# A change to a kernel

A Trainium2 kernel in raw Bass. Each change is traced through the code before it is run; then its result is given, and at the end why.

## The inputs

From the reference program:

~~~python
D_MODEL = 1024
BATCH = 1
SEQ = 512
DEPTH = 1
DEC_BATCH = 8
DEC_SEQ = 4
PAST_LEN = 2048
PAGE_SIZE = 128
SSD_HEADS = 8
SSD_HEAD_DIM = 64
SSD_INNER = SSD_HEADS * SSD_HEAD_DIM
SSD_GROUPS = 2
SSD_STATE = 128
SSD_CONV = 4
SSD_CHUNK = 128
CONV_DIM = SSD_INNER + 2 * SSD_GROUPS * SSD_STATE
ATT_HEADS = 8
ATT_HEAD_DIM = 64
ATT_INNER = ATT_HEADS * ATT_HEAD_DIM
IDX_HEADS = 8
IDX_DIM = 64
TOPK_MAX = 256
Q_BLOCK = 128
N_BUCKETS = 32
MAX_DISTANCE = 128
MEM_TOKENS = 256
MEM_HEADS = 4
MEM_HEAD_DIM = 128
MEM_INNER = MEM_HEADS * MEM_HEAD_DIM
PEER_HEADS = 8
PEER_KEYS = 128
PEER_EXPERTS = PEER_KEYS * PEER_KEYS
PEER_HALF = 128
PEER_QDIM = 2 * PEER_HALF
PEER_TOPK = 16
PEER_BLOCK = 128
MIX_WIDTH = SSD_INNER + ATT_INNER
IN_SPLITS = (SSD_INNER, CONV_DIM, SSD_HEADS, ATT_INNER, ATT_INNER, ATT_INNER, IDX_HEADS * IDX_DIM, IDX_DIM, IDX_HEADS)
IN_COLS = sum(IN_SPLITS)
ALPHA = (2.0 * DEPTH) ** 0.25
BETA = (8.0 * DEPTH) ** -0.25
LN_EPS = 1e-5
~~~

The reference program's inputs, by name, type and shape:

~~~text
x_prompt: float32 [1, 512, 1024]
mem_prompt: float32 [1, 256, 1024]
x_sample: float32 [8, 4, 1024]
cache_k: float32 [161, 128, 8, 64]
cache_v: float32 [161, 128, 8, 64]
cache_kidx: float32 [161, 128, 64]
cache_mem_k: float32 [8, 256, 4, 128]
cache_mem_v: float32 [8, 256, 4, 128]
state_ssm: float32 [8, 8, 64, 128]
state_conv: float32 [8, 3, 1024]
page_table: int32 [8, 16]
w_in: float32 [1024, 3664]
conv_w: float32 [4, 1024]
conv_b: float32 [1024]
dt_bias: float32 [8]
a_log: float32 [8]
d_skip: float32 [8]
ssd_norm_w: float32 [512]
rel_bias: float32 [32, 8]
w_out: float32 [1024, 1024]
ln1_g: float32 [1024]
ln1_b: float32 [1024]
w_cq: float32 [1024, 512]
w_ck: float32 [1024, 512]
w_cv: float32 [1024, 512]
w_co: float32 [512, 1024]
ln2_g: float32 [1024]
ln2_b: float32 [1024]
peer_wq: float32 [1024, 2048]
peer_subkeys: float32 [8, 2, 128, 128]
peer_u: float32 [16384, 1024]
peer_v: float32 [16384, 1024]
ln3_g: float32 [1024]
ln3_b: float32 [1024]
~~~

## The kernel

This version passes the check below. Parts that the changes do not touch are left out, as marked.

~~~python
from contextlib import ExitStack
import numpy as np
import concourse.bass as bass
from concourse import mybir
F32 = mybir.dt.float32
F32R = mybir.dt.float32r
I32 = mybir.dt.int32
U32 = mybir.dt.uint32
ALU = mybir.AluOpType
ACT = mybir.ActivationFunctionType
AX_X = mybir.AxisListType.X
P = 128
D = 1024
KD = D // P
SEQ, NB, TS = 512, 8, 4
NS = NB * TS
NT = SEQ + NS
HALF = NT // 2
NTILE = SEQ // P + 1
STILE = NTILE - 1
H, HD = 8, 64
CONV = 1024
NPAGE, PAGE = 16, 128
PAST = NPAGE * PAGE
NKEY = PAST + NS
NBUCKET = 32
MH, MD, MEM = 4, 128, 256
PH, NKEYS, TOPK = 8, 128, 16
ALPHA = 2.0 ** 0.25
EPS = 1e-5
NOT_SELECTED = -1e30
NOT_CAUSAL = -2e38
PICKED = -3e38
OFF_Z, OFF_XBC, OFF_DT, OFF_Q, OFF_K, OFF_V, OFF_QI, OFF_KI, OFF_WI = (
    0, 512, 1536, 1544, 2056, 2568, 3080, 3592, 3656)
B_XBC, B_Q, B_K, B_QI, B_KI, NBLK = 0, 8, 12, 16, 20, 21
S_DT, S_KI, S_WI, NSMALL = 0, 8, 72, 80
VEC = {}
_at = 0
for _name, _n in (("ssd_norm_w", 512), ("dt_bias", H), ("a_log", H), ("d_skip", H), ("bias_far", H)):
    VEC[_name] = (_at, _n)
    _at += _n
NVEC = _at
def rows(t):
    return P if t < STILE else NS
def cols(t):
    return slice(t * P, t * P + rows(t))
class Link:
    def __init__(self, eng, own):
        self.eng, self.own, self.count = eng, own, {}
    def count_up(self, ins, sem):
        self.count[id(sem)] = self.count.get(id(sem), 0) + 1
        ins.then_inc(sem, 1)
    def __call__(self, ins, sem=None):
        sem = self.own if sem is None else sem
        self.count_up(ins, sem)
        self.eng.wait_ge(sem, self.count[id(sem)])
class Ctx:
    def __init__(self, nc, A):
        self.nc, self.A = nc, A
        self.stack, self.sems = ExitStack(), []
        self.psum = self.stack.enter_context(nc.psum_tensor("psum", [P, 8, 512], F32))
        self.bank = [self.psum[:, i] for i in range(8)]
    def pair(self, i):
        return self.psum[:, 2 * i:2 * i + 2, 0:HALF]
    def keep(self, stack, name, shape, side="left"):
        return stack.enter_context(self.nc.sbuf_tensor(name, shape, F32, side=side))
    def sem(self, name, software_dma=False):
        s = self.nc.alloc_semaphore(name)
        if not software_dma:
            self.sems.append(s)
        return s
    def reset_semaphores(self):
        spans = []
        for num in sorted(s.num for s in self.sems):
            if spans and spans[-1][1] == num:
                spans[-1][1] = num + 1
            else:
                spans.append([num, num + 1])
        with self.nc.Block() as block:
            @block.gpsimd
            def _(pool):
                for lo, hi in spans:
                    pool.sem_clear(range(lo, hi))
        for s in self.sems:
            self.nc.release_semaphore(s)
        self.sems = []
def stage_project(c):
    nc, A, bank = c.nc, c.A, c.bank
    RING = 4
    with ExitStack() as es:
        def sb(name, shape, dt=F32):
            return es.enter_context(nc.sbuf_tensor(name, shape, dt))
        xT = sb("xT", [P, KD, NT])
        wblk = sb("wblk", [P, RING, KD, P])
        wrow = sb("wrow", [P, 2, KD, 512])
        wsmall = sb("wsmall", [P, KD, NSMALL])
        krow = sb("krow", [P, 2, NTILE, P])
        crow = sb("crow", [NS + 3, CONV])
        x_in, small_in, state_in = c.sem("x_in"), c.sem("wsmall_in"), c.sem("state_conv_in")
# ... lines 101 to 106 stand in the diff
        NROW = 3 * NTILE
        with nc.Block() as block:
            @block.sync
            def _(sp):
                sp.dma_start(xT[:], A["xT"]).then_inc(x_in, 16)
                for j in range(NBLK):
                    if j >= RING:
                        sp.wait_ge(blk_mm, j - RING + 1)
                    sp.dma_start(wblk[:, j % RING], A["w_blk"][j]).then_inc(blk_in[j % RING], 16)
                    if j == 2:
                        sp.dma_start(c.convin_s[:, :, :, 0:3], A["state_convT"]).then_inc(state_in, 16)
                for i in range(2):
                    sp.dma_start(wrow[:, i], A["w_row"][i]).then_inc(row_in[i], 16)
                sp.dma_start(wsmall[:], A["w_small"]).then_inc(small_in, 16)
                sp.wait_ge(state_in, 16)
            @block.tensor
            def _(pe):
                pe.wait_ge(x_in, 16)
                for j in range(NBLK):
# ... lines 126 to 150 stand in the diff
                        pe.wait_ge(row_in[i], 16)
                    else:
                        pe.wait_ge(small_in, 16)
# ... lines 154 to 160 stand in the diff
                        width = 512 if i < 2 else NSMALL
                        for k in range(KD):
                            last = nc.tensor.matmul(bank[n % 4][0:rows(t), 0:width], xT[:, k, cols(t)],
                                                    w[:, k, 0:width], start=k == 0, stop=k == KD - 1)
                        last.then_inc(row_mm, 1)
                        n += 1
            @block.scalar
# ... lines 168 to 185 stand in the diff
                        act.wait_ge(row_mm, n + 1)
                        dst = (c.z, c.v, c.small)[i]
                        nc.scalar.activation(dst[0:rows(t), t], bank[n % 4][0:rows(t), 0:dst.shape[2]],
                                             ACT.Copy).then_inc(row_ev, 1)
                        n += 1
# ... lines 191 to 223 stand in the diff
                pool.wait_ge(blk_dve, B_Q)
                pool.dma_start(A["conv_p"][0], crow[0:3, :]).then_inc(store, 16)
# ... lines 226 to 232 stand in the diff
                    pool.dma_start(A["k_s"][:, o:o + P], krow[0:NS, j % 2, STILE]).then_inc(kst[j % 2], 16)
                pool.wait_ge(row_ev, NROW)
                pool.dma_start(A["v_p"].rearrange("(t p) n -> p t n", p=P), c.v[:, 0:STILE]).then_inc(store, 16)
                pool.dma_start(A["v_s"], c.v[0:NS, STILE]).then_inc(store, 16)
                pool.dma_start(A["kidx_p"].rearrange("(t p) n -> p t n", p=P),
                               c.small[:, 0:STILE, S_KI:S_KI + HD]).then_inc(store, 16)
                pool.dma_start(A["kidx_s"], c.small[0:NS, STILE, S_KI:S_KI + HD]).then_inc(store, 16)
                pool.wait_ge(store, 16 * (1 + NB + 4))
                pool.wait_ge(kst[0], 64)
                pool.wait_ge(kst[1], 64)
def stage_ssd(c):
    nc, A, bank = c.nc, c.A, c.bank
    with ExitStack() as es:
        def sb(name, shape, dt=F32):
            return es.enter_context(nc.sbuf_tensor(name, shape, dt))
        convw, convb = sb("convw", [P, KD, 4]), sb("convb", [P, KD])
        acc = sb("conv_acc", [P, 2, NT])
        xbcT = sb("xbcT", [P, KD, NT])
        xsN, BN = sb("xsN", [P, 512]), sb("BN", [P, 256])
        dtN, aN = sb("dtN", [P, NTILE, H]), sb("aN", [P, NTILE, H])
        negA = sb("negA", [P, H])
        u, w1, w2 = sb("sp_u", [P, NTILE, H]), sb("sp_1", [P, NTILE, H]), sb("sp_2", [P, NTILE, H])
        aexp = sb("aexp", [P, H, P])
        seg, M = sb("seg", [P, H, P]), sb("Mdecay", [P, H, P])
        Sm = sb("Smask", [P, 2, P])
        acum, last_, dte, ea, edl = (sb(n, [P, H]) for n in ("acum", "alast", "dte", "ea", "edl"))
        xd, xdd, y, t1 = (sb(n, [P, 512]) for n in ("xd", "xdd", "yssd", "yt"))
        hT = sb("stateT", [P, 512])
        rms = sb("rms", [P, 4])
        CTm = sb("CTm", [P, 2, NB, NS])
        stT = sb("stT", [P, NB, 512])
        stN = sb("stN", [P, NB, 4, P])
        aexp64 = sb("aexp64", [NS, H, HD])
        xddm = sb("xddm", [NS, NB, 512])
        eD = sb("eD", [P, 4, NB])
        ssmo = sb("ssmo", [P, 4, P])
        conv_in, st_in = c.sem("ssd_in"), c.sem("state_in")
        conv_done, xbc_ready = c.sem("conv_done"), c.sem("xbc_ready")
        d_own, a_own = c.sem("ssd_dve"), c.sem("ssd_act")
        names = ("dt_pre", "dt_e", "tr_mm", "tr_ev", "a_ready", "cum_mm", "seg_pre", "decay", "ea_pre", "ea_done",
                 "m_ready", "y_mm", "y_done", "sz_done", "rms_pre", "rms_sqrt", "yn_ready", "ynT_mm", "ynT_ev",
                 "xdd_ready", "st_mm", "h_ready", "ho_mm", "ho_ev", "ns_mm", "ns_ev", "eD_mm", "eD_done", "ctm")
        s = {n: c.sem("ssd_" + n) for n in names}
        store = c.sem("ssd_store")
        vec = lambda name, n=P: c.vecs[0:n, VEC[name][0]:VEC[name][0] + VEC[name][1]]
        def by_head(ap, n, width=HD):
            return ap.unsqueeze(2).to_broadcast([n, H, width])
        with nc.Block() as block:
            @block.sync
            def _(sp):
                sp.dma_start(convw[:], A["conv_w"]).then_inc(conv_in, 16)
                sp.dma_start(convb[:], A["conv_b"]).then_inc(conv_in, 16)
                sp.dma_start(stT[:], A["state_ssmT"]).then_inc(st_in, 16)
                sp.dma_start(stN[:], A["state_ssm"]).then_inc(st_in, 16)
                sp.wait_ge(s["ho_ev"], 1)
                sp.dma_start(A["ssm_p"].rearrange("(k p) n -> p k n", p=P), ssmo[:]).then_inc(store, 16)
                sp.wait_ge(s["ns_ev"], NB)
                sp.dma_start(A["ssm_s"].rearrange("b (k p) n -> p b k n", p=P), stN[:]).then_inc(store, 16)
                sp.wait_ge(store, 32)
            @block.tensor
            def _(pe):
                pe.wait_ge(xbc_ready, 2 * KD)
                for t in range(NTILE):
                    n = rows(t)
                    sample = t == STILE
                    tri = c.tri if not sample else c.triS
                    if t:
                        pe.wait_ge(s["ynT_ev"], t)
                        pe.wait_ge(s["y_done"], t)
                        pe.wait_ge(s["h_ready"], t)
                    for k in range(6):
                        dst = bank[0][0:n, k * P:(k + 1) * P] if k < 4 else bank[1][0:n, (k - 4) * P:(k - 3) * P]
                        ins = nc.tensor.transpose(dst, xbcT[:, k, cols(t)], c.ident[:])
                    ins.then_inc(s["tr_mm"], 1)
                    pe.wait_ge(s["a_ready"], t + 1)
                    nc.tensor.matmul(bank[2][0:n, 0:H], tri[0:n, 0:n], aN[0:n, t], start=True, stop=True)
                    nc.tensor.matmul(bank[2][0:n, H:2 * H], c.ones[0:n, 0:n] if not sample else c.onesS[:],
                                     aN[0:n, t], start=True, stop=True)
                    for h in range(H):
                        nc.tensor.matmul(bank[3 + h // 4][0:n, (h % 4) * n:(h % 4 + 1) * n], aexp[0:n, h, 0:n],
                                         tri[0:n, 0:n], start=True, stop=True)
                    for g in range(2):
                        ins = nc.tensor.matmul(bank[5][0:n, g * n:(g + 1) * n], xbcT[:, 4 + g, cols(t)],
                                               xbcT[:, 6 + g, cols(t)], start=True, stop=True)
# ... lines 317 to 329 left out
                    elif t:
                        for g in range(2):
                            ins = nc.tensor.matmul(bank[7][0:n, g * 256:(g + 1) * 256], xbcT[:, 6 + g, cols(t)],
# ... lines 333 to 341 left out
                    for k in range(4):
                        ins = nc.tensor.transpose(bank[1][:, k * n:(k + 1) * n], y[0:n, k * P:(k + 1) * P],
                                                  c.ident[0:n, 0:n])
                    ins.then_inc(s["ynT_mm"], 1)
                pe.wait_ge(s["h_ready"], STILE)
                for k in range(4):
                    ins = nc.tensor.transpose(bank[3][:, k * P:(k + 1) * P], hT[:, k * P:(k + 1) * P], c.ident[:])
# ... lines 349 to 363 left out
            def _(act):
# ... lines 365 to 368 left out
                for k in range(KD):
# ... lines 370 to 372 left out
                    nc.scalar.activation(xbcT[:, k, SEQ:NT], acc[:, k % 2, SEQ:NT], ACT.Silu,
# ... lines 374 to 377 left out
                for t in range(NTILE):
# ... lines 379 to 387 left out
                    nc.scalar.activation(c.mixedT[:, 0:4, cols(t)],
                                         bank[1][:, 0:4 * n].rearrange("p (k n) -> p k n", k=4),
                                         ACT.Copy).then_inc(s["ynT_ev"], 1)
                act.wait_ge(s["ho_mm"], 1)
                nc.scalar.activation(ssmo[:], bank[3][:].rearrange("p (k n) -> p k n", k=4),
                                     ACT.Copy).then_inc(s["ho_ev"], 1)
# ... lines 394 to 397 left out
            def _(dve):
# ... lines 399 to 405 left out
                for t in range(NTILE):
                    n = rows(t)
                    link(V.tensor_scalar(w1[0:n, t], dtN[0:n, t], -1.0, None, ALU.mult))
                    link(V.tensor_tensor(w1[0:n, t], w1[0:n, t], dtN[0:n, t], ALU.min),
                         s["dt_pre"] if t == STILE else None)
# ... lines 411 to 427 left out
                for k in range(KD):
# ... lines 429 to 431 left out
                    as_ = acc[:, k % 2, SEQ:NT].rearrange("p (b t) -> p b t", b=NB)
                    for tap in range(4):
                        w = convw[:, k, tap:tap + 1]
                        sem = conv_done if tap == 3 else None
                        xp, xs = c.convin_p[:, k, tap:tap + SEQ], c.convin_s[:, k, :, tap:tap + TS]
# ... lines 437 to 443 left out
                for g in range(2):
                    link(V.tensor_tensor(CTm[:, g], xbcT[:, 6 + g, SEQ:NT].unsqueeze(1).to_broadcast([P, NB, NS]),
                                         c.bcol[:], ALU.mult), s["ctm"] if g else None)
                for t in range(NTILE):
                    n = rows(t)
                    sample = t == STILE
# ... lines 450 to 505 left out
                link(V.tensor_copy(aexp64[:], by_head(aN[0:NS, STILE], NS)))
# ... lines 507 to 516 left out
def stage_dsa_prompt(c):
    nc, A, bank = c.nc, c.A, c.bank
# ... lines 519 to 521 left out
    with ExitStack() as es:
# ... lines 523 to 544 left out
        with nc.Block() as block:
# ... lines 546 to 556 left out
            def _(pe):
# ... lines 558 to 565 left out
                def scores(t):
                    nk = (t + 1) * P
                    for h in range(H):
# ... lines 569 to 572 left out
                        nc.tensor.matmul(bank[h % 2][:, 0:nk], c.qiT[lo:lo + HD, h // 2, cols(t)],
                                         c.kiT[lo:lo + HD, 0:nk], start=True, stop=True).then_inc(s["idx_mm"], 1)
                def attend(t):
                    nk = (t + 1) * P
                    def tail(h):
# ... lines 578 to 581 left out
                        for k in range(t + 1):
                            ins = nc.tensor.transpose(bank[4 + h % 2][:, k * P:(k + 1) * P],
                                                      E[:, h % 2, k * P:(k + 1) * P], c.ident[:])
# ... lines 585 to 590 left out
                    for h in range(H):
# ... lines 592 to 595 left out
                        nc.tensor.matmul(bank[2 + h % 2][:, 0:nk], c.qT[lo:lo + HD, h // 2, cols(t)],
                                         c.kT[lo:lo + HD, h // 2, 0:nk], start=True, stop=True).then_inc(s["qk_mm"], 1)
# ... lines 598 to 605 left out
                    for k in range(4):
                        ins = nc.tensor.transpose(bank[7][:, k * P:(k + 1) * P], o[:, k * P:(k + 1) * P], c.ident[:])
# ... lines 608 to 614 left out
            def _(act):
# ... lines 616 to 624 left out
                def attend(t):
                    nk = (t + 1) * P
                    for h in range(H):
# ... lines 628 to 636 left out
                        nc.scalar.activation(PT[:, h % 2, 0:t + 1], bank[4 + h % 2][:, 0:nk].rearrange(
                            "p (k q) -> p k q", q=P), ACT.Copy).then_inc(s["pt"], 1)
                    act.wait_ge(s["attT_mm"], t + 1)
                    nc.scalar.activation(c.mixedT[:, 4:8, cols(t)], bank[7][:].rearrange("p (k q) -> p k q", k=4),
                                         ACT.Copy).then_inc(s["attT"], 1)
# ... lines 642 to 712 left out
def stage_dsa_sample(c):
    nc, A, bank = c.nc, c.A, c.bank
    HT = H * TS
    HB = NB // 2
    NKC = PAST // 512
    topk = min(256, (PAST + TS) // 4)
    UP = 512 // PAGE
    RING = 6
    with ExitStack() as es:
# ... lines 722 to 746 left out
        ring = sb("kvring", [P, RING, UP * 512])
# ... lines 748 to 755 left out
        kv_in = [c.sem(f"kv_in{i}") for i in range(RING)]
# ... lines 757 to 760 left out
        with nc.Block() as block:
            @block.sync
            def _(sp):
                for dst, src in ((relb, "rel_bias"), (oh, "bucket_past"), (ohn, "bucket_new"),
                                 (exp_rows, "expand_rows"), (hmask, "head_mask"), (omask, "out_mask"),
                                 (tsel, "t_sel"), (tsum, "t_sum"), (wmask, "w_mask")):
                    sp.dma_start(dst[:], A[src]).then_inc(s["c_in"], 16)
# ... lines 768 to 779 left out
                for g in range(2):
                    for src in (A["kT_pages"], A["v_pages"]):
                        for at in range(g * HB * NPAGE, (g + 1) * HB * NPAGE, UP):
                            if n >= RING:
                                sp.wait_ge(kv_used, n - RING + 1)
                            for j in range(UP):
                                page = sp.value_load(pt[0:1, at + j:at + j + 1], min_val=0,
                                                     max_val=src.shape[0] - 1)
                                sp.dma_start(ring[:, n % RING, j * 512:(j + 1) * 512],
                                             src[bass.ds(page, 1)].rearrange("a p n -> p (a n)")
                                             ).then_inc(kv_in[n % RING], 16)
                            n += 1
            @block.gpsimd
            def _(pool):
                pool.dma_start(odd[:], c.qiT[HD:P, :, SEQ:NT]).then_inc(s["odd_in"], 16)
                pool.wait_ge(s["odd_in"], 16)
            @block.scalar
            def _(act):
# ... lines 798 to 806 left out
                for q in range(NKC + 1):
                    w = 512 if q < NKC else NS
                    src = bank[q] if q < NKC else bank[7]
                    if q == 0:
                        act.wait_ge(s["sel_mm"], NB)
                    nc.scalar.activation(sc[:, q * 512:q * 512 + w], src[0:NS, 0:w], ACT.Copy
                                         ).then_inc(s["sc_ready"], 1)
                for g in range(2):
# ... lines 815 to 821 left out
                    for q in range(5):
# ... lines 823 to 825 left out
                        if q < 4:
                            nc.scalar.activation(PT[:, 4 * q:4 * q + 4],
                                                 bank[5 + q % 2][:].rearrange("p (k r) -> p k r", k=4),
                                                 ACT.Copy).then_inc(s["pt"], 1)
                        else:
                            nc.scalar.activation(PT[0:NS, NPAGE], bank[5 + q % 2][0:NS, 0:P], ACT.Copy
                                                 ).then_inc(s["pt"], 1)
                    act.wait_ge(s["ot_mm"], HB * (g + 1))
                    nc.scalar.activation(c.mixedT[:, 4:8, SEQ + HB * TS * g:SEQ + HB * TS * (g + 1)],
                                         bank[7][:, 128:128 + 4 * HB * TS].rearrange("p (k r) -> p k r", k=4),
                                         ACT.Copy).then_inc(s["ot"], 1)
            @block.tensor
            def _(pe):
# ... lines 839 to 843 left out
                for b in range(NB):
                    pe.wait_ge(s[f"ki_in{b % 2}"], 16 * NPAGE * (b // 2 + 1))
                    lhsT = qiS[:, b].rearrange("d h t -> d (h t)")
                    for q in range(NKC + 1):
# ... lines 848 to 850 left out
                        elif b:
                            pe.wait_ge(s["relu"], b * (NKC + 1))
                        w, rhs = (512, kiS[:, b % 2, q * 512:(q + 1) * 512]) if q < NKC else (
                            NS, c.kiT[0:HD, SEQ:NT])
# ... lines 855 to 862 left out
                for g in range(2):
# ... lines 864 to 877 left out
                    for b in range(HB):
                        for q in range(NKC):
                            n = unit(g, 0, b, q)
                            pe.wait_ge(kv_in[n % RING], 16 * UP * (n // RING + 1))
                            kk = ring[:, n % RING].rearrange("p (j k n) -> p k j n", j=UP, k=4)
# ... lines 883 to 886 left out
                        for k in range(4):
                            ins = nc.tensor.matmul(bank[NKC][:, 0:NS], Q[:, b, k], c.kT[:, k, SEQ:NT], start=False,
# ... lines 889 to 891 left out
                    for q in range(5):
                        if q >= 2:
                            pe.wait_ge(s["pt"], 5 * g + q - 1)
                        for k in range(4 * q, min(4 * q + 4, NPAGE + 1)):
                            m = P if k < NPAGE else NS
                            ins = nc.tensor.transpose(bank[5 + q % 2][0:m, (k % 4) * P:(k % 4 + 1) * P],
                                                      Pm[:, k * P:k * P + m], c.ident[:])
# ... lines 899 to 907 left out
                    for b in range(HB):
# ... lines 909 to 911 left out
                        for q in range(NKC):
                            n = unit(g, 1, b, q)
                            pe.wait_ge(kv_in[n % RING], 16 * UP * (n // RING + 1))
                            for j in range(UP):
                                ins = nc.tensor.matmul(bank[5 + b % 2][0:HT, :],
                                                       PT[:, q * UP + j, b * HT:(b + 1) * HT],
                                                       ring[:, n % RING, j * 512:(j + 1) * 512],
                                                       start=q == 0 and j == 0, stop=False)
                            ins.then_inc(kv_used, 1)
                        nc.tensor.matmul(bank[5 + b % 2][0:HT, :], PT[0:NS, NPAGE, b * HT:(b + 1) * HT],
                                         c.v[0:NS, STILE], start=False, stop=True).then_inc(s["pv_mm"], 1)
# ... lines 923 to 928 left out
            def _(dve):
# ... lines 930 to 934 left out
                for k in range(4):
                    link(V.tensor_copy(qi[:, 0, k], c.qiT[0:HD, k, SEQ:NT].rearrange("d (b t) -> d b t", b=NB)))
                    link(V.tensor_copy(qi[:, 1, k], odd[:, k].rearrange("d (b t) -> d b t", b=NB)),
                         s["q_ready"] if k == 3 else None)
                link(V.tensor_tensor(wx[:], c.small[0:NS, STILE, S_WI:S_WI + H].unsqueeze(2).to_broadcast([NS, H, TS]),
# ... lines 940 to 956 left out
                for g in range(2):
# ... lines 958 to 960 left out
                    for b in range(HB):
                        own = Q[:, b, :, b * HT:(b + 1) * HT].rearrange("p k (h t) -> p k h t", t=TS)
                        at = SEQ + (g * HB + b) * TS
                        for k in range(4):
                            link(V.tensor_tensor(own[:, k],
                                                 c.qT[:, k, at:at + TS].unsqueeze(1).to_broadcast([P, H, TS]),
# ... lines 967 to 994 left out
def stage_mix(c):
    nc, A, bank = c.nc, c.A, c.bank
    with ExitStack() as es:
# ... lines 998 to 1006 left out
        with nc.Block() as block:
            @block.sync
            def _(sp):
                sp.dma_start(w[:], A["w_out"]).then_inc(s["in"], 16)
                sp.dma_start(x[:, 0:STILE], A["x_rows"][0:SEQ].rearrange("(t p) n -> p t n", p=P)).then_inc(s["in"], 16)
                sp.dma_start(x[0:NS, STILE], A["x_rows"][SEQ:NT]).then_inc(s["in"], 16)
                sp.dma_start(gb[:], A["ln1"].to_broadcast([P, 2, D])).then_inc(s["in"], 16)
            @block.tensor
            def _(pe):
                pe.wait_ge(s["in"], 64)
                def trans(t):
# ... lines 1018 to 1021 left out
                    for k in range(KD):
                        ins = nc.tensor.transpose(bank[4 + k // 4][:, (k % 4) * n:(k % 4 + 1) * n],
                                                  c.h[0:n, t, k * P:(k + 1) * P], c.ident[0:n, 0:n])
                    ins.then_inc(s["tr_mm"], 1)
                for t in range(NTILE):
                    if t >= 2:
                        pe.wait_ge(s["res"], t - 1)
                    for q in range(2):
                        for k in range(KD):
                            ins = nc.tensor.matmul(bank[2 * (t % 2) + q][0:rows(t), :], c.mixedT[:, k, cols(t)],
# ... lines 1032 to 1035 left out
                trans(STILE)
            @block.scalar
            def _(act):
                for t in range(NTILE):
# ... lines 1040 to 1043 left out
                    nc.scalar.activation(c.hT[:, 0:4, cols(t)], bank[4][:, 0:4 * n].rearrange("p (k n) -> p k n", k=4),
                                         ACT.Copy)
                    nc.scalar.activation(c.hT[:, 4:8, cols(t)], bank[5][:, 0:4 * n].rearrange("p (k n) -> p k n", k=4),
                                         ACT.Copy).then_inc(s["tr"], 1)
# ... lines 1048 to 1062 left out
def stage_memory(c):
    nc, A, bank = c.nc, c.A, c.bank
    with ExitStack() as es:
# ... lines 1066 to 1073 left out
        q = sb("q_mem", [P, MH, NT])
# ... lines 1075 to 1088 left out
        with nc.Block() as block:
            @block.sync
            def _(sp):
                for dst, src in ((memT, "memT"), (wck, "w_ck"), (wcv, "w_cv"), (wcq, "w_cq"), (wco, "w_co")):
                    sp.dma_start(dst[:], A[src]).then_inc(s["in"], 16)
# ... lines 1094 to 1109 left out
            def _(pe):
# ... lines 1111 to 1122 left out
                for h in range(MH):
# ... lines 1124 to 1128 left out
                    for k in range(KD):
                        ins = nc.tensor.matmul(bank[2 + h % 2][:, 0:NS], wcq[:, k, h * P:(h + 1) * P],
                                               c.hT[:, k, SEQ:NT], start=k == 0, stop=k == KD - 1)
# ... lines 1132 to 1134 left out
                for t in range(NTILE):
                    n = rows(t)
                    sample = t == STILE
                    if not sample:
                        for h in range(MH):
                            ins = nc.tensor.matmul(bank[h // 2][:, (h % 2) * MEM:(h % 2 + 1) * MEM], q[:, h, cols(t)],
# ... lines 1141 to 1153 left out
                    for h in range(MH):
                        for m in range(2):
                            ins = nc.tensor.transpose(bank[2 + m][:, h * n:(h + 1) * n],
                                                      Pm[0:n, h, m * P:(m + 1) * P], c.ident[0:n, 0:n])
# ... lines 1158 to 1182 left out
                    for k in range(KD):
                        ins = nc.tensor.transpose(bank[(4, 7)[k // 4]][:, (k % 4) * n:(k % 4 + 1) * n],
                                                  c.h[0:n, t, k * P:(k + 1) * P], c.ident[0:n, 0:n])
# ... lines 1186 to 1188 left out
            def _(act):
                act.wait_ge(s["kv_mm"], 4 + MH)
                for h in range(MH):
                    nc.scalar.activation(mkT[:, h], bank[4 + h // 2][:, (h % 2) * MEM:(h % 2 + 1) * MEM],
                                         ACT.Copy).then_inc(s["kv_ev"], 1)
                for h in range(MH):
                    act.wait_ge(s["q_mm"], h + 1)
                    nc.scalar.activation(q[:, h, 0:SEQ], bank[h % 2][:], ACT.Copy)
                    nc.scalar.activation(q[:, h, SEQ:NT], bank[2 + h % 2][:, 0:NS], ACT.Copy).then_inc(s["q_ev"], 1)
                for t in range(NTILE):
                    n = rows(t)
                    act.wait_ge(s["max"], t + 1)
                    for h in range(MH):
                        src = bank[h // 2][:, (h % 2) * MEM:(h % 2 + 1) * MEM] if t < STILE else \
                            bank[h if h < 2 else h + 4][0:NS, 0:MEM]
                        nc.scalar.activation(Pm[0:n, h], src, ACT.Exp, bias=mx[0:n, h:h + 1], scale=SCALE,
                                             accum_out=den[0:n, h:h + 1]).then_inc(s["exp"], 1)
                    act.wait_ge(s["trp_mm"], t + 1)
                    for m in range(2):
                        nc.scalar.activation(PT[:, :, m, 0:n], bank[2 + m][:, 0:MH * n].rearrange(
                            "p (h n) -> p h n", h=MH), ACT.Copy).then_inc(s["pt"], 1)
                    act.wait_ge(s["o_mm"], t + 1)
                    nc.scalar.activation(oT[:, :, 0:n], bank[4][:, 0:MH * n].rearrange("p (h n) -> p h n", h=MH),
                                         ACT.Copy).then_inc(s["oT"], 1)
# ... lines 1213 to 1215 left out
                    nc.scalar.activation(c.hT[:, 0:4, cols(t)], bank[4][:, 0:4 * n].rearrange("p (k n) -> p k n", k=4),
                                         ACT.Copy)
                    nc.scalar.activation(c.hT[:, 4:8, cols(t)], bank[7][:, 0:4 * n].rearrange("p (k n) -> p k n", k=4),
                                         ACT.Copy).then_inc(s["tr"], 1)
            @block.vector
            def _(dve):
# ... lines 1222 to 1228 left out
                for h in range(MH):
                    link(V.tensor_tensor(qm[:, h], q[:, h, SEQ:NT].unsqueeze(1).to_broadcast([P, NB, NS]), c.bcol[:],
                                         ALU.mult), s["qm"] if h == MH - 1 else None)
                for t in range(NTILE):
                    n = rows(t)
                    dve.wait_ge(s["log_mm"], t + 1)
                    if t < STILE:
# ... lines 1236 to 1252 left out
def stage_route(c):
    nc, A, bank = c.nc, c.A, c.bank
    NJ = 2 * PH
    RING = 3
    with ExitStack() as es:
        def sb(name, shape, dt=F32):
            return es.enter_context(nc.sbuf_tensor(name, shape, dt))
        wq = sb("wq", [P, RING, KD, P])
        sk = sb("subkeys", [P, NJ, NKEYS])
        qp = sb("qp", [P, 2, NT])
        S = sb("S", [P, NTILE, NJ * NKEYS])
# ... lines 1264 to 1275 left out
        wq_in = [c.sem(f"wq_in{i}") for i in range(RING)]
# ... lines 1277 to 1280 left out
        with nc.Block() as block:
            @block.sync
            def _(sp):
                sp.dma_start(sk[:], A["subkeysT"]).then_inc(sk_in, 16)
                for j in range(NJ):
                    if j >= RING:
                        sp.wait_ge(q_mm, j - RING + 1)
                    sp.dma_start(wq[:, j % RING], A["wq_blk"][j]).then_inc(wq_in[j % RING], 16)
            @block.tensor
            def _(pe):
                pe.sem_inc(res_mm, 1)
                pe.wait_ge(sk_in, 16)
                def scores(j):
# ... lines 1294 to 1296 left out
                    for t in range(NTILE):
                        dst = bank[4 + j % 2][:, t * P:(t + 1) * P] if t < STILE else bank[6 + j % 2][0:NS, 0:P]
                        ins = nc.tensor.matmul(dst, qp[:, j % 2, cols(t)], sk[:, j], start=True, stop=True)
                    ins.then_inc(s_mm, 1)
                for j in range(NJ):
                    pe.wait_ge(wq_in[j % RING], 16 * (j // RING + 1))
                    if j >= 2:
                        pe.wait_ge(q_ev, j - 1)
                    for q in range(2):
                        for k in range(KD):
                            ins = nc.tensor.matmul(c.pair(j % 2)[:, q], wq[:, j % RING, k],
                                                   c.hT[:, k, q * HALF:(q + 1) * HALF],
# ... lines 1309 to 1313 left out
                for t in range(NTILE):
# ... lines 1315 to 1319 left out
                    for q in range(3):
                        ins = nc.tensor.transpose(bank[0][:, q * P:(q + 1) * P], res[:, q], c.ident[:])
                    ins.then_inc(res_mm, 1)
            @block.scalar
            def _(act):
                def scores(j):
# ... lines 1326 to 1328 left out
                    nc.scalar.activation(S[:, 0:STILE, j * NKEYS:(j + 1) * NKEYS],
                                         bank[4 + j % 2][:].rearrange("p (t n) -> p t n", t=STILE),
                                         ACT.Copy).then_inc(s_ev, 1)
                    nc.scalar.activation(S[0:NS, STILE, j * NKEYS:(j + 1) * NKEYS], bank[6 + j % 2][0:NS, 0:P],
                                         ACT.Copy).then_inc(s_ev, 1)
                for j in range(NJ):
# ... lines 1335 to 1337 left out
                    nc.scalar.activation(qp[:, j % 2].rearrange("p (c t) -> p c t", c=2), c.pair(j % 2),
                                         ACT.Copy).then_inc(q_ev, 1)
# ... lines 1340 to 1342 left out
                for t in range(NTILE):
# ... lines 1344 to 1347 left out
                    nc.scalar.activation(c.slots[:, :, cols(t)],
                                         bank[0][:, 0:3 * P].rearrange("p (q n) -> p q n", q=3)[:, :, 0:n],
                                         ACT.Copy).then_inc(res_ev, 1)
            @block.vector
            def _(dve):
                V = nc.vector
                V.memset(S[:, STILE], 0.0).then_inc(zero, 1)
# ... lines 1355 to 1397 left out
GS = 4
NG = NKEYS // GS
TB = 64
NTB = SEQ // TB
GCOL = GS * NT
U_START = 2
def stage_gates(c):
    nc, A, bank = c.nc, c.A, c.bank
    with ExitStack() as es:
# ... lines 1407 to 1422 left out
        with nc.Block() as block:
# ... lines 1424 to 1456 left out
            def _(act):
                act.sem_inc(g_ev, 2)
                def body(tok, n, at, b, u):
                    act.wait_ge(g_mm, n + 3)
                    nc.scalar.activation(G[:, b % 2, :, bass.ds(at, 4)].rearrange("p j t -> p t j"),
                                         bank[u][:].rearrange("p (t j) -> p t j", t=4), ACT.Copy).then_inc(g_ev, 1)
# ... lines 1463 to 1466 left out
            def _(sp):
                first = 0
                for b, (tok0, count) in enumerate(blocks):
# ... lines 1470 to 1472 left out
                    dst = A["gates"][:, :, b * GS * TB:b * GS * TB + GS * w]
                    if b < NTB:
                        sp.dma_start(dst.rearrange("g p n -> p g n"),
                                     G[:, b % 2].rearrange("p (g j) t -> p g (j t)", j=GS)).then_inc(stored[b % 2], 16)
                    else:
                        for j in range(GS):
                            sp.dma_start(dst[:, :, j * NS:(j + 1) * NS].rearrange("g p t -> p g t"),
# ... lines 1480 to 1483 left out
def stage_experts(c):
    nc, A, bank = c.nc, c.A, c.bank
    with ExitStack() as es:
        def sb(name, shape, dt=F32):
            return es.enter_context(nc.sbuf_tensor(name, shape, dt))
        hH, hL = sb("hH", [P, KD, NT], F32R), sb("hL", [P, KD, NT], F32R)
# ... lines 1490 to 1492 left out
        a, wf = sb("acts", [P, 2, NT]), sb("wf", [P, NT])
        wH, wL = sb("wH", [P, GS, NT], F32R), sb("wL", [P, GS, NT], F32R)
# ... lines 1495 to 1509 left out
        with nc.Block() as block:
            @block.sync
            def _(sp):
                def body(g, p, last):
                    for j in range(GS):
                        n = g * GS + j
                        sp.wait_ge(u_split, n + 1)
                        src = A["uT"][bass.ds(n, 1)] if not isinstance(n, int) else A["uT"][n:n + 1]
                        sp.dma_start(u[:, j % 2], src.rearrange("a p k n -> p (a k) n")).then_inc(u_in[j % 2], 16)
                loop(sp, body)
            @block.gpsimd
            def _(pool):
                for g in range(2):
                    pool.dma_start(G[:, g], A["gates"][g]).then_inc(G_in[g], 16)
                def body(g, p, last):
                    for j in range(GS):
                        n = g * GS + j
                        pool.wait_ge(v_split, n + 1)
                        src = A["v_rows"][bass.ds(n, 1)] if not isinstance(n, int) else A["v_rows"][n:n + 1]
                        pool.dma_start(v[:, j % 2], src.rearrange("a p n -> p (a n)")).then_inc(v_in[j % 2], 16)
                    if not last:
# ... lines 1531 to 1535 left out
            def _(act):
                act.sem_inc(u_act, R)
                def high_u(n, j):
                    act.wait_ge(u_in[j % 2], (n - j % 2) * 8 + 16)
                    act.wait_ge(u_mm, n + 1)
                    nc.scalar.activation(uH[:, j % 2], u[:, j % 2], ACT.Copy).then_inc(u_hi, 1)
                high_u(0, 0)
                def body(g, p, last):
                    for j in range(GS):
                        n = g * GS + j
                        if not (last and p == 1 and j == GS - 1):
# ... lines 1547 to 1549 left out
                        nc.scalar.activation(vH[:, j], v[:, j % 2], ACT.Copy).then_inc(v_hi, 1)
                        act.wait_ge(u_mm, n + 1 + R)
                        act.wait_ge(w_done, n + 1)
                        nc.scalar.activation(a[:, j % 2].rearrange("p (c t) -> p c t", c=2), c.pair(j % 2),
# ... lines 1554 to 1556 left out
            def _(dve):
# ... lines 1558 to 1573 left out
                def body(g, p, last):
# ... lines 1575 to 1577 left out
                    for j in range(GS):
                        n = g * GS + j
                        if not (last and p == 1 and j == GS - 1):
# ... lines 1581 to 1591 left out
                        own(V.tensor_tensor(wf[:, SEQ:NT], a[:, j % 2, SEQ:NT],
# ... lines 1593 to 1596 left out
                    for k in range(KD):
                        dve.wait_ge(v_mm, g * KD + k + 2)
                        yk = y[:, k].rearrange("p (c t) -> p c t", c=2)
                        V.tensor_tensor(yk, yk, c.pair(2 + k % 2), ALU.add).then_inc(y_added, 1)
# ... lines 1601 to 1603 left out
            def _(pe):
# ... lines 1605 to 1607 left out
                def body(g, p, last):
                    for j in range(GS):
# ... lines 1610 to 1612 left out
                        for q in range(2):
                            dst, cs = c.pair(j % 2)[:, q], slice(q * HALF, (q + 1) * HALF)
                            parts = [(w, x, k) for k in range(KD) for w, x in ((uH, hH), (uH, hL), (uL, hH))]
                            for m, (w, x, k) in enumerate(parts):
                                ins = nc.tensor.matmul(dst, w[:, j % 2, k], x[:, k, cs], start=m == 0,
                                                       stop=m == len(parts) - 1)
                        ins.then_inc(u_mm, 1)
                    for k in range(KD):
                        pe.wait_ge(y_added, g * KD + k + 1)
                        for q in range(2):
                            dst, cs = c.pair(2 + k % 2)[:, q], slice(q * HALF, (q + 1) * HALF)
                            parts = [(w, x, j) for j in range(GS) for w, x in ((vH, wH), (vH, wL), (vL, wH))]
                            for m, (w, x, j) in enumerate(parts):
# ... lines 1626 to 1628 left out
                                ins = nc.tensor.matmul(dst, w[:, j, k * P:(k + 1) * P], x[:, j, cs], start=m == 0,
# ... lines 1630 to 1632 left out
def stage_finish(c):
    nc, A, bank = c.nc, c.A, c.bank
    with ExitStack() as es:
# ... lines 1636 to 1643 left out
        with nc.Block() as block:
            @block.tensor
            def _(pe):
                for t in range(NTILE):
# ... lines 1648 to 1650 left out
                    for k in range(KD):
                        ins = nc.tensor.transpose(bank[2 * (t % 2) + k // 4][0:n, (k % 4) * P:(k % 4 + 1) * P],
                                                  c.hT[:, k, cols(t)], c.ident[:])
# ... lines 1654 to 1674 left out
            def _(sp):
                sp.dma_start(gb[:], A["ln3"].to_broadcast([P, 2, D])).then_inc(s["gb"], 16)
                for t in range(NTILE):
                    sp.wait_ge(s["out"], t + 1)
                    dst = A["y_p"][t * P:(t + 1) * P] if t < STILE else A["y_s"]
                    sp.dma_start(dst, out[0:rows(t), t]).then_inc(s["store"], 16)
# ... lines 1681 to 1692 left out
def build(nc, A, upto=99, dump=None):
    c = Ctx(nc, A)
    with c.stack, ExitStack() as right:
        c.ident = c.keep(c.stack, "ident", [P, P])
# ... lines 1697 to 1708 left out
        c.const = {"ident": c.ident, "iota": c.iota, "tri": c.tri, "low": c.low, "lowneg": c.lowneg, "ones": c.ones, "triS": c.triS, "lowS": c.lowS, "lowSneg": c.lowSneg, "onesS": c.onesS, "bsel": c.bsel, "bcol": c.bcol}
        stage_constants(c)
        with ExitStack() as mid:
            c.mixedT = c.keep(mid, "mixedT", [P, KD, NT])
            with ExitStack() as att:
                c.qT = c.keep(att, "qT", [P, 4, NT])
                c.kT = c.keep(att, "kT", [P, 4, NT])
                c.qiT = c.keep(att, "qiT", [P, 4, NT])
                c.kiT = c.keep(att, "kiT", [P, NT])
                c.v = c.keep(att, "v", [P, NTILE, 512])
                c.small = c.keep(att, "small", [P, NTILE, NSMALL])
                with ExitStack() as ssd:
                    c.convin_p = c.keep(ssd, "convin_p", [P, KD, SEQ + 3])
                    c.convin_s = c.keep(ssd, "convin_s", [P, KD, NB, TS + 3])
# ... lines 1723 to 1734 left out
            c.hT = c.keep(right, "hT", [P, KD, NT], "right")
# ... lines 1736 to 1741 left out
        with ExitStack() as routed:
            c.slots = c.keep(routed, "slots", [P, 3, NT], "right")
# ... lines 1744 to 1790 left out
def layouts(x):
# ... lines 1792 to 1801 left out
    out = {
        "xT": chunks(c(xr.T)),
        "x_rows": xr,
        "w_blk": c(chunks(wt).reshape(P, KD, NBLK, P).transpose(2, 0, 1, 3)),
# ... lines 1806 to 1844 left out
def kernel(**inputs):
# ... lines 1846 to 1854 left out
    A["gates"] = nc.dram_tensor("gate_table", [NG, P, GCOL], F32, kind="Internal").ap()
# ... lines 1856 to 1858 left out
~~~

## The check

Each version is built for the chip and then run in the instruction-level simulator with its race detector on. The run must end, and the outputs must be finite and agree with the reference within bounds. A version can fail by a data race, a semaphore race, a deadlock, NaN or inf, wrong values, a read of memory that it has not written, or a refusal by the build. The simulator fills memory that was never written with NaN and refuses most reads of bytes that still belong to an earlier tile. The race detector takes semaphore waits and drains, with what follows from them, as order. Queue order serves between TensorE's matmuls and transposes, except in the row-tile case below; on another engine it does not order a compute instruction's write after an earlier compute instruction's read, whatever the distance. It also counts as data races, when nothing orders them, two engines on one PSUM bank and 32-partition quadrant, reads included; two matmuls from different row tiles of one tiling mode into one bank and quadrant; and two Pool instructions in which different Q7 cores both read or both write the same 16 partitions, the cores being counted from each operand's start partition. A wait on an engine's compute instruction covers its earlier compute instructions. Most reads of SBUF or PSUM bytes last written under another tensor's name are refused, padding included.

## Change 1, to the kernel above

~~~diff
--- before.py
+++ after.py
@@ -101,6 +101,7 @@
         blk_in = [c.sem(f"wblk_in{i}") for i in range(RING)]
         row_in = [c.sem(f"wrow_in{i}") for i in range(2)]
         blk_mm, blk_act, blk_dve = c.sem("blk_mm"), c.sem("blk_act"), c.sem("blk_dve")
+        k_mm, k_ev = c.sem("krow_mm"), c.sem("krow_ev")
         row_mm, row_ev = c.sem("row_mm"), c.sem("row_ev")
         pad_done, store = c.sem("pad_done"), c.sem("proj_store", True)
         kst = [c.sem(f"krow_store{i}", True) for i in range(2)]
@@ -126,25 +127,25 @@
                     pe.wait_ge(blk_in[j % RING], 16 * (j // RING + 1))
                     if j >= 2:
                         pe.wait_ge(blk_act, j - 1)
-                        pe.wait_ge(blk_dve, j - 1)
-                    big, little, tall = bank[j % 2], bank[2 + j % 2], bank[4 + j % 2]
-                    for k in range(KD):
-                        nc.tensor.matmul(big[:], wblk[:, j % RING, k], xT[:, k, 0:SEQ],
-                                         start=k == 0, stop=k == KD - 1)
-                    for k in range(KD):
-                        last = nc.tensor.matmul(little[:, 0:NS], wblk[:, j % RING, k], xT[:, k, SEQ:NT],
-                                                start=k == 0, stop=k == KD - 1)
+                        pe.wait_ge(blk_dve, min(j - 1, B_Q))
+                    for q in range(2):
+                        for k in range(KD):
+                            last = nc.tensor.matmul(c.pair(j % 2)[:, q], wblk[:, j % RING, k],
+                                                    xT[:, k, q * HALF:(q + 1) * HALF],
+                                                    start=k == 0, stop=k == KD - 1)
                     if j < B_Q:
                         for k in range(KD):
-                            last = nc.tensor.matmul(tall[0:NS + 3, 0:P], xT[:, k, SEQ - 3:NT],
+                            last = nc.tensor.matmul(bank[4 + j % 2][0:NS + 3, 0:P], xT[:, k, SEQ - 3:NT],
                                                     wblk[:, j % RING, k], start=k == 0, stop=k == KD - 1)
-                    if B_K <= j < B_QI:
+                    last.then_inc(blk_mm, 1)
+                    if B_K < j <= B_QI:
+                        pe.wait_ge(blk_act, j)
+                        if j >= B_K + 3:
+                            pe.wait_ge(k_ev, j - B_K - 2)
                         for t in range(NTILE):
-                            dst = tall[:, t * P:(t + 1) * P] if t < STILE else bank[6 + j % 2][0:NS, 0:P]
-                            for k in range(KD):
-                                last = nc.tensor.matmul(dst, xT[:, k, cols(t)], wblk[:, j % RING, k],
-                                                        start=k == 0, stop=k == KD - 1)
-                    last.then_inc(blk_mm, 1)
+                            dst = bank[4 + j % 2][:, t * P:(t + 1) * P] if t < STILE else bank[6 + j % 2][0:NS, 0:P]
+                            last = nc.tensor.transpose(dst, c.kT[:, j - 1 - B_K, cols(t)], c.ident[:])
+                        last.then_inc(k_mm, 1)
                 n = 0
                 for i in range(3):
                     if i < 2:
@@ -154,7 +155,6 @@
                     for t in range(NTILE):
                         if n < 2:
                             pe.wait_ge(blk_act, NBLK)
-                            pe.wait_ge(blk_dve, NBLK)
                         if n >= 4:
                             pe.wait_ge(row_ev, n - 3)
                         w = wrow[:, i] if i < 2 else wsmall
@@ -168,18 +168,25 @@
             def _(act):
                 for j in range(NBLK):
                     act.wait_ge(blk_mm, j + 1)
-                    big = bank[j % 2]
                     if j < B_Q:
-                        dst = c.convin_p[:, j, 3:3 + SEQ]
-                    elif j < B_K:
-                        dst = c.qT[:, j - B_Q, 0:SEQ]
+                        if j == 0:
+                            act.wait_ge(state_in, 16)
+                        nc.scalar.activation(c.convin_s[:, j, :, 3:3 + TS], c.pair(j % 2)[:, 1, SEQ - HALF:HALF]
+                                             .rearrange("p (b t) -> p b t", b=NB), ACT.Copy)
+                        nc.scalar.activation(c.convin_p[:, j, 3:3 + HALF], c.pair(j % 2)[:, 0], ACT.Copy)
+                        nc.scalar.activation(c.convin_p[:, j, 3 + HALF:3 + SEQ], c.pair(j % 2)[:, 1, 0:SEQ - HALF],
+                                             ACT.Copy).then_inc(blk_act, 1)
+                        continue
+                    if j < B_K:
+                        dst = c.qT[:, j - B_Q]
                     elif j < B_QI:
-                        dst = c.kT[:, j - B_K, 0:SEQ]
+                        dst = c.kT[:, j - B_K]
                     elif j < B_KI:
-                        dst = c.qiT[:, j - B_QI, 0:SEQ]
+                        dst = c.qiT[:, j - B_QI]
                     else:
-                        dst = c.kiT[:, 0:SEQ]
-                    nc.scalar.activation(dst, big[:], ACT.Copy).then_inc(blk_act, 1)
+                        dst = c.kiT[:]
+                    nc.scalar.activation(dst.rearrange("p (c t) -> p c t", c=2), c.pair(j % 2),
+                                         ACT.Copy).then_inc(blk_act, 1)
                 n = 0
                 for i in range(3):
                     for t in range(NTILE):
@@ -191,33 +198,18 @@
             @block.vector
             def _(dve):
                 nc.vector.memset(c.convin_p[:, :, 0:3], 0.0).then_inc(pad_done, 1)
-                for j in range(NBLK):
+                for j in range(B_Q):
                     dve.wait_ge(blk_mm, j + 1)
-                    little, tall = bank[2 + j % 2], bank[4 + j % 2]
-                    if j < B_Q:
-                        dve.wait_ge(state_in, 16)
-                        dst = c.convin_s[:, j, :, 3:3 + TS]
-                    elif j < B_K:
-                        dst = c.qT[:, j - B_Q, SEQ:NT]
-                    elif j < B_QI:
-                        dst = c.kT[:, j - B_K, SEQ:NT]
-                    elif j < B_KI:
-                        dst = c.qiT[:, j - B_QI, SEQ:NT]
-                    else:
-                        dst = c.kiT[:, SEQ:NT]
-                    src = little[:, 0:NS]
-                    if j < B_Q:
-                        src = src.rearrange("p (b t) -> p b t", b=NB)
-                    last = nc.vector.tensor_copy(dst, src)
-                    if j < B_Q:
-                        last = nc.vector.tensor_copy(crow[:, j * P:(j + 1) * P], tall[0:NS + 3, 0:P])
-                    if B_K <= j < B_QI:
-                        if j >= B_K + 2:
-                            dve.wait_ge(kst[j % 2], 32)
-                        nc.vector.tensor_copy(krow[:, j % 2, 0:STILE],
-                                              tall[:].rearrange("p (t n) -> p t n", t=STILE))
-                        last = nc.vector.tensor_copy(krow[0:NS, j % 2, STILE], bank[6 + j % 2][0:NS, 0:P])
-                    last.then_inc(blk_dve, 1)
+                    nc.vector.tensor_copy(crow[:, j * P:(j + 1) * P],
+                                          bank[4 + j % 2][0:NS + 3, 0:P]).then_inc(blk_dve, 1)
+                for i in range(4):
+                    dve.wait_ge(k_mm, i + 1)
+                    if i >= 2:
+                        dve.wait_ge(kst[i % 2], 32)
+                    nc.vector.tensor_copy(krow[:, i % 2, 0:STILE],
+                                          bank[4 + (i + 1) % 2][:].rearrange("p (t n) -> p t n", t=STILE))
+                    nc.vector.tensor_copy(krow[0:NS, i % 2, STILE],
+                                          bank[6 + (i + 1) % 2][0:NS, 0:P]).then_inc(k_ev, 1)
                 dve.wait_ge(pad_done, 1)
             @block.gpsimd
             def _(pool):
@@ -226,7 +218,7 @@
                 for b in range(NB):
                     pool.dma_start(A["conv_s"][b], crow[3 + TS * b + 1:3 + TS * (b + 1), :]).then_inc(store, 16)
                 for j in range(B_K, B_QI):
-                    pool.wait_ge(blk_dve, j + 1)
+                    pool.wait_ge(k_ev, j - B_K + 1)
                     o = (j - B_K) * P
                     pool.dma_start(A["k_p"].rearrange("(t p) n -> p t n", p=P)[:, :, o:o + P],
                                    krow[:, j % 2, 0:STILE]).then_inc(kst[j % 2], 16)
~~~

### Trace

1. The hunks in order.
- Hunk 1: new semaphores `k_mm`, `k_ev`.
- Hunk 2 (PE): block matmuls go to `c.pair(j % 2)[:, q]` in two halves of HALF = 272 columns; the `blk_dve` wait is capped at B_Q = 8; k rows come from transposes of `c.kT` into banks 4 to 7 for j = 13..16, counted on `k_mm`.
- Hunk 3 (PE row phase): `pe.wait_ge(blk_dve, NBLK)` is removed.
- Hunk 4 (ACT): evacuates the whole pair, including the `convin_s` sample columns; `blk_act` still rises once per j.
- Hunk 5 (DVE): 8 `crow` copies on `blk_dve`, then 4 `krow` copy pairs on `k_ev`.
- Hunk 6 (Pool): k stores wait on `k_ev`.

2. Shapes and banks. `pair(i)` is `psum[:, 2i:2i+2, 0:HALF]`: pair 0 is banks 0 and 1, pair 1 is banks 2 and 3. Each output is 272 fp32 inside one bank, under 512. `xT[:, k, q*272:(q+1)*272]` covers 0..543 = NT. Each half is its own group with `start=k == 0` in its own bank. The transposes read `c.kT[:, ., cols(t)]` of shape [128,128] or [128,32] in SBUF, with fp32 `c.ident[:]`, and write [128,128] or [32,128] in PSUM. These are legal shapes. SBUF does not grow.

3. ACT slices for j < 8. Half 1 holds tokens 272..543. Sample tokens 512..543 sit at columns 240..271, which is `SEQ - HALF:HALF` = 240:272, 32 columns = 8 × 4. `convin_p[3:275]` takes tokens 0..271 and `convin_p[275:515]` takes columns 0..239 of half 1, tokens 272..511. The destinations are disjoint. `convin_s[..., 0:3]` comes by DMA and j = 0 waits `state_in`. The memset writes `convin_p[:, :, 0:3]` only. For j ≥ 8, 544 = 2 × 272 matches the rearrange. All tokens land where they did before.

4. Reuse of pairs. PE at j waits `blk_act >= j - 1`, so ACT has finished block j − 2, the last reader of the same pair. At j = 2 that is count 1, at j = 20 count 19. The increment for j < 8 is on the third activation, and a wait on an engine's compute instruction covers its earlier compute instructions. ACT reads only after `blk_mm >= j + 1`. Only ACT now reads banks 0 to 3, and the row phase waits `blk_act >= 21` at n = 0. These banks are ordered.

5. Ring `wblk`. SP refills slot j % 4 after `blk_mm >= j - 3`. `blk_mm` now fires before the transposes, which read `c.kT` and `c.ident`, not `wblk`. The last `wblk` reader of block j carries the increment, so the refill is safe.

6. Banks 4 and 5 in the conv part. PE writes bank 4 + j % 2 for j < 8 after `blk_dve >= j - 1`. DVE raises `blk_dve` to 8. From j = 9 PE waits `min(j - 1, 8)` = 8, which is reached. So the first transposes, at j = 13 into banks 5 and 7, follow the last `crow` copy.

7. The transposes by hand.
- j = 13: `blk_act >= 13` means block 12 is in `kT[:, 0]`; reads index 0; banks 5, 7; `k_mm` = 1.
- j = 14: `blk_act >= 14`, index 1; banks 4, 6; `k_mm` = 2.
- j = 15: `blk_act >= 15`, `k_ev >= 1`; index 2; banks 5, 7; `k_mm` = 3.
- j = 16: `blk_act >= 16`, `k_ev >= 2`; index 3; banks 4, 6; `k_mm` = 4.
DVE trip i reads banks 4 + (i+1) % 2 and 6 + (i+1) % 2: 5/7, 4/6, 5/7, 4/6, matching. Is a bank rewritten while DVE reads it? At j = 15, `k_ev >= 1` closes trip 0; at j = 16, `k_ev >= 2` closes trip 1. `k_ev` sits on the second copy and covers the first. Every `kT` read follows its ACT write under the name `kT`.

8. Deadlock? PE at j = 13 needs ACT block 12, which needs `blk_mm >= 13`, given at j = 12. At j = 15 it needs DVE trip 0, which needs `k_mm >= 1` only. DVE trips 2 and 3 need `kst[0]`, `kst[1]` at 32; Pool gives them at j = 12 and 13 after `k_ev >= 1`, `>= 2`, and its earlier wait `blk_dve >= 8` is met. No cycle forms.

9. `krow` slots. DVE trip i writes slot i % 2; Pool j = 12 + i reads slot j % 2 = i % 2 after `k_ev >= i + 1`, at offset o = 128·i. Trip 2 overwrites slot 0 after `kst[0] >= 32`, both stores of j = 12. Could other increments meet that wait? The stores of j = 14 are issued only after `k_ev >= 3`, which follows that wait, so only two DMAs can have counted. The totals of 64 are four DMAs per semaphore, as the final waits ask. Pool reads slot STILE only on partitions 0..31, which DVE writes.

10. Waits lost with the removed lines. `blk_dve >= NBLK` guarded DVE reads of banks 2 and 3, which no longer exist. The row phase writes banks n % 4 only, so trailing DVE reads of banks 4 and 6 touch different banks. DVE's `state_in` wait moved to ACT with the write. Across stages, Pool waits `k_ev >= 4` and then `kst` at 64, so DVE's last copy is done before Pool ends; the stage boundary lines are left out.

11. Values. `kT` holds W^T x in fp32; its transpose is the same k as the old direct product, up to summation rounding at most. Transposes in one bank write disjoint columns and do not accumulate; the Trainium skill, "PSUM — Partial Sum Buffer", states that a start flag clears bits, not data, so earlier columns survive. All PE work here spans 128 contraction rows, so no row-tile conflict arises.

12. Weighing. No step reached a fault. The riskiest new access is the PE rewrite of banks 5/7 and 4/6 at j = 15 and 16 against DVE's `krow` copies, closed by `pe.wait_ge(k_ev, j - B_K - 2)`; next is the PE read of `c.kT`, closed by `pe.wait_ge(blk_act, j)`. The forecast is that this version passes.

Verdict before the run: it passes the check (chance of passing: 90 in 100).

### Result

The version passed the check.

## Why change 1 passed

A near version failed with a data race:

~~~text
PsumBankConflict: PSUM bank conflict (core 0): DVE READ(psum) and the earlier Activation READ(psum) both use PSUM bank 1, partitions 0-31, and nothing orders them: the earlier instruction is Activation instruction #2 and engine DVE is only synchronized with Activation instructions through #0.
Prior Instruction I-753 : ACT Activation out=[dt.float32@convin_p_set+275:[[4120, 128], [1, 240]]] in=[dt.float32@psum_set+512:[[4096, 128], [1, 240]], 0, 1, 0] func=ActivationFunctionType.Copy  update:S[blk_act]++1
Current Instruction I-836 : DVE TensorCopy wait:S[state_conv_in]>=16 out=[dt.float32@convin_s_set+3:[[448, 128], [7, 8], [1, 4]]] in=[dt.float32@psum_set+752:[[4096, 128], [1, 32]]] 
~~~

From that version to this one:

~~~diff
--- before.py
+++ after.py
@@ -170,4 +170,8 @@
                     act.wait_ge(blk_mm, j + 1)
                     if j < B_Q:
+                        if j == 0:
+                            act.wait_ge(state_in, 16)
+                        nc.scalar.activation(c.convin_s[:, j, :, 3:3 + TS], c.pair(j % 2)[:, 1, SEQ - HALF:HALF]
+                                             .rearrange("p (b t) -> p b t", b=NB), ACT.Copy)
                         nc.scalar.activation(c.convin_p[:, j, 3:3 + HALF], c.pair(j % 2)[:, 0], ACT.Copy)
                         nc.scalar.activation(c.convin_p[:, j, 3 + HALF:3 + SEQ], c.pair(j % 2)[:, 1, 0:SEQ - HALF],
@@ -197,8 +201,4 @@
                 for j in range(B_Q):
                     dve.wait_ge(blk_mm, j + 1)
-                    if j == 0:
-                        dve.wait_ge(state_in, 16)
-                    nc.vector.tensor_copy(c.convin_s[:, j, :, 3:3 + TS],
-                                          c.pair(j % 2)[:, 1, SEQ - HALF:HALF].rearrange("p (b t) -> p b t", b=NB))
                     nc.vector.tensor_copy(crow[:, j * P:(j + 1) * P],
                                           bank[4 + j % 2][0:NS + 3, 0:P]).then_inc(blk_dve, 1)
~~~

After the change both halves of a block share `c.pair(j % 2)`, so bank 1 (and bank 3) holds prompt tokens 272..511 in columns 0..239 and sample tokens 512..543 in columns 240..271. The old kernel kept these in separate banks, `big` for ScalarE and `little` for VectorE, and that kept the two readers apart. The deciding rule comes from the message and from the Trainium skill, "PSUM — Partial Sum Buffer": two engines on one bank and quadrant collide unless ordered, even two reads at disjoint columns. Message and page agree.

The passing version gives the `convin_s` copy to ScalarE, `nc.scalar.activation(c.convin_s[:, j, :, 3:3 + TS], c.pair(j % 2)[:, 1, SEQ - HALF:HALF] ...`, so one engine reads banks 0 to 3. VectorE reads only banks 4 to 7.

The near version left that copy on VectorE. I-753 reads `psum_set+512`, 240 columns, which is bank 1 from column 0. I-836 reads `psum_set+752`, 512 + 240, 32 columns of the same bank. Both engines wait on `blk_mm`, and VectorE also on `state_in`; it has no wait on `blk_act`. By that page the overlap gives status 1004 and mostly wrong reads on a chip; not run.

The trace in hindsight. Step 4 decided it with "Only ACT now reads banks 0 to 3", backed by the column count 240:272 of step 3. The trace stated this as a fact and did not test the shared bank as a suspicion; step 12 named the rewrites of banks 4 to 7 as the riskiest access instead. Step 10 rested on left-out lines for the stage boundary, and step 11 assumed the PE transpose returns the fp32 values; the pass settles both for the simulator's check only.

To carry over. When a change packs matmul outputs from separate PSUM banks into one bank, list every engine that reads that bank afterwards. Two engines reading it must be ordered, by semaphore waits or what follows from them, even at disjoint columns, unless they keep to different quadrants.
